# A change to a kernel

A Trainium2 kernel in raw Bass. Each change is traced through the code before it is run; then its result is given, and at the end why.

## The inputs

From the reference program:

~~~python
D_MODEL = 1024
BATCH = 1
SEQ = 1024
DEPTH = 2
N_MIXERS = 2
N_CONV_LAYERS = (DEPTH + N_MIXERS - 1) // N_MIXERS
N_MLA_LAYERS = DEPTH // N_MIXERS
CONV_WIDTH = 3
N_HEADS = 8
Q_LORA_RANK = 384
KV_LORA_RANK = 256
QK_NOPE_DIM = 128
QK_ROPE_DIM = 64
QK_HEAD_DIM = QK_NOPE_DIM + QK_ROPE_DIM
V_HEAD_DIM = 128
LATENT_DIM = Q_LORA_RANK + KV_LORA_RANK + QK_ROPE_DIM
ROPE_THETA = 10000.0
Q_BLOCK = 128
N_GROUPS = 8
EXPERTS_PER_GROUP = 8
N_EXPERTS = N_GROUPS * EXPERTS_PER_GROUP
TOP_K = 2
D_FF_EXPERT = 384
MOE_BLOCK = 128
RMS_EPS = 1e-6
MAX_POS_OFFSET = 1024
kernel_name = 'hybrid_conv_mla_hier_moe_encoder'
_drawn_inputs = setup_inputs
def setup_inputs(seed: int = 0) -> dict:
    key = jax.random.key(seed)
    ks = iter(jax.random.split(key, 32))
    f32 = jnp.float32
    def w(shape, fan_in):
        return jax.random.normal(next(ks), shape, f32) * (fan_in ** -0.5)
    def gain(shape):
        return 1.0 + 0.02 * jax.random.normal(next(ks), shape, f32)
    x = jax.random.normal(next(ks), (BATCH, SEQ, D_MODEL), f32)
    offsets = jax.random.randint(next(ks), (BATCH, 1), 0, MAX_POS_OFFSET, dtype=jnp.int32)
    positions = offsets + jnp.arange(SEQ, dtype=jnp.int32)[None, :]
    nc, nm, L = N_CONV_LAYERS, N_MLA_LAYERS, DEPTH
    return {
        'x': x,
        'positions': positions,
        'conv_norm_w': gain((nc, D_MODEL)),
        'conv_w_in': w((nc, D_MODEL, 3 * D_MODEL), D_MODEL),
        'conv_k': w((nc, CONV_WIDTH, D_MODEL), CONV_WIDTH),
        'conv_w_out': w((nc, D_MODEL, D_MODEL), D_MODEL),
        'mla_norm_w': gain((nm, D_MODEL)),
        'mla_w_down': w((nm, D_MODEL, LATENT_DIM), D_MODEL),
        'mla_q_lat_norm': gain((nm, Q_LORA_RANK)),
        'mla_kv_lat_norm': gain((nm, KV_LORA_RANK)),
        'mla_w_q_up': w((nm, Q_LORA_RANK, N_HEADS * QK_HEAD_DIM), Q_LORA_RANK),
        'mla_w_kv_up': w((nm, KV_LORA_RANK, N_HEADS * (QK_NOPE_DIM + V_HEAD_DIM)), KV_LORA_RANK),
        'mla_q_head_norm': gain((nm, QK_HEAD_DIM)),
        'mla_k_head_norm': gain((nm, QK_HEAD_DIM)),
        'mla_w_out': w((nm, N_HEADS * V_HEAD_DIM, D_MODEL), N_HEADS * V_HEAD_DIM),
        'ffn_norm_w': gain((L, D_MODEL)),
        'router_w_group': w((L, D_MODEL, N_GROUPS), D_MODEL),
        'router_b_group': 0.01 * jax.random.normal(next(ks), (L, N_GROUPS), f32),
        'router_w_expert': w((L, D_MODEL, N_EXPERTS), D_MODEL),
        'router_b_expert': 0.01 * jax.random.normal(next(ks), (L, N_EXPERTS), f32),
        'exp_w_gate': w((L, N_EXPERTS, D_MODEL, D_FF_EXPERT), D_MODEL),
        'exp_w_up': w((L, N_EXPERTS, D_MODEL, D_FF_EXPERT), D_MODEL),
        'exp_w_down': w((L, N_EXPERTS, D_FF_EXPERT, D_MODEL), D_FF_EXPERT),
    }
def setup_inputs(seed=0):
    import zlib
    import numpy as np
    out = dict(_drawn_inputs(seed))
    spreads = {}
    factors = {'mla_norm_w': 8.0,
     'mla_q_lat_norm': 8.0,
     'mla_kv_lat_norm': 8.0,
     'mla_q_head_norm': 8.0,
     'mla_k_head_norm': 8.0,
     'router_b_group': 5.728,
     'router_b_expert': 4.174}
    for name, (base, spread) in spreads.items():
        noise = np.random.default_rng([zlib.crc32(name.encode()), seed]).standard_normal(out[name].shape)
        drawn = base * np.exp(spread * noise) if base else spread * noise
        out[name] = __import__('jax').numpy.asarray(drawn.astype(out[name].dtype))
    for name, factor in factors.items():
        out[name] = (out[name] * factor).astype(out[name].dtype)
    return out
~~~

## The kernel

This version passes the check below. Parts that the changes do not touch are left out, as marked.

~~~python
from contextlib import ExitStack
import numpy as np
import concourse.bass as bass
from concourse import mybir
F32 = mybir.dt.float32
I32 = mybir.dt.int32
BF16 = mybir.dt.bfloat16
F32R = mybir.dt.float32r
ALU = mybir.AluOpType
ACT = mybir.ActivationFunctionType
X = mybir.AxisListType.X
P = 128
D, S = 1024, 1024
KD = D // P
NT = S // P
EPS = 1e-6
BANK = 512
NE, NG, EG = 64, 8, 8
NL = NG + NE
FF = 384
KF = FF // P
RANKS = 64
# ... lines 23 to 31 left out
AHEAD, DOWN_AHEAD = 2, 4
GU_SLOTS, DOWN_SLOTS = 4, 2
def wait(eng, sem, value):
    if isinstance(value, int) and value <= 0:
        return
    eng.wait_ge(sem, value)
class Chain:
    def __init__(self, eng, sem):
        self.eng, self.sem, self.base, self.n = eng, sem, 0, 0
    def at(self, base):
        self.base, self.n = base, 0
    def mark(self, ins):
        ins.then_inc(self.sem, 1)
        self.n += 1
    def sync(self, ins=None):
        if ins is not None:
            self.mark(ins)
        self.eng.wait_ge(self.sem, self.base + self.n)
class Core:
    def __init__(self, nc, ins, out, ctx):
# ... lines 52 to 62 left out
        self.logits = sb("logits", [P, NT, NL])
        self.w_router = sb("w_router", [P, KD, NL])
        self.ident = sb("ident", [P, P])
        self.before = sb("before", [P, P], BF16)
        self.ones = sb("ones", [P, P], BF16)
        self.rank_of_col = sb("rank_of_col", [P, 2, RANKS])
        self.row_plus_1 = sb("row_plus_1", [P, 1])
        self.from_last = sb("from_last", [P, EG])
        self.round_start = sb("round_start", [P, MAXR])
        self.upper_half = sb("upper_half", [P, 1])
# ... lines 73 to 76 left out
        self.norm_w = sb("norm_w", [P, 4, KD])
        self.xw = sb("xw", [P, 2, 4, 2])
        self.gather_idx = sb("gather_idx", [P, NE], I32)
        self.scatter_idx = sb("scatter_idx", [P, NE], I32)
        self.col_idx = sb("col_idx", [P, 4, 1], I32)
        self.n_rounds = sb("n_rounds", [P, 1], I32)
        self.pos_i = sb("pos_i", [P, NT], I32)
# ... lines 84 to 90 stand in the diff
        self.coded = self.typed("coded", at, [P, 2, NT, 2, NE], BF16)
# ... lines 92 to 100 stand in the diff
        self.picked = sb("picked", [P, 3, NT, EG])
        self.bias = sb("bias", [P, NL])
        self.ps = ctx.enter_context(nc.psum_tensor("ps", [P, 8, BANK], F32))
        self.h_rows = nc.dram_tensor("h_rows", [S, D], F32, kind="Internal").ap()
        self.y_rows = nc.dram_tensor("y_rows", [2 * S, D], F32, kind="Internal").ap()
    def typed(self, name, at, shape, dt, place=None):
        place = self.arena_at if place is None else place
        t = self.nc.alloc_sbuf_tensor_at(name, shape, dt, offset=place + 4 * at)
        return t[tuple(slice(None) for _ in shape)]
    def carve(self, place=None):
        at = [0]
        place = self.arena[:, 0:self.arena_words] if place is None else place
        words = place.shape[1]
        def piece(*shape):
            n = int(np.prod(shape))
            a = place[:, at[0]:at[0] + n]
            at[0] += n
            assert at[0] <= words, (at[0], words)
            if len(shape) == 2:
                a = a.rearrange("p (a b) -> p a b", b=shape[1])
            elif len(shape) == 3:
                a = a.rearrange("p (a b c) -> p a b c", b=shape[1], c=shape[2])
            elif len(shape) == 4:
                a = a.rearrange("p (a b c d) -> p a b c d", b=shape[1], c=shape[2], d=shape[3])
            return a
        piece.at = at
        return piece
def bc(ap, axis, n):
    a = ap.unsqueeze(axis)
    shape = list(a.shape)
    shape[axis] = n
    return a.broadcast_to(shape)
# ... lines 133 to 142 left out
class Norm:
    def __init__(self, c, sems, which, route, banks, logit_bank=None, split=None):
# ... lines 145 to 156 left out
        if route:
            self.logits_ready = sems("norm_logits_ready")
            self.logits_copied = sems("norm_logits_copied")
            self.route_step = sems("norm_route_step")
# ... lines 161 to 170 left out
    def dve_var(self, dve, t):
        c = self.c
        dve.wait_ge(self.squares, t + 1)
        dve.tensor_scalar(c.var[:, t:t + 1], c.sumsq[:, t:t + 1], 1.0 / D, EPS,
                          ALU.mult, ALU.add).then_inc(self.var_ready, 1)
# ... lines 176 to 192 left out
    def pe_turn(self, pe, t):
        c = self.c
        pe.wait_ge(self.rows_ready, t + 1)
        for g in range(2):
            n = 2 * t + g
            wait(pe, self.evacuated, n - 1)
# ... lines 199 to 203 left out
    def pe_turn_x(self, pe, t, g, x_added):
# ... lines 205 to 207 left out
        wait(pe, self.evacuated, n - 1)
# ... lines 209 to 213 left out
    def dve_evacuate_x(self, dve, t, g):
        c = self.c
        dve.wait_ge(self.turns, 2 * t + g + 1)
        if g == 0:
            wait(dve, self.logits_ready, t - 1)
# ... lines 219 to 232 left out
    def dve_evacuate_split(self, dve, t):
        c = self.c
        cols = slice(t * P, (t + 1) * P)
        for g in range(2):
            dve.wait_ge(self.turns, 2 * t + g + 1)
            dve.tensor_tensor(self.split[:, 0, 4 * g:4 * g + 4, cols],
                              c.ps[:, self.banks[g], :].rearrange("p (a b) -> p a b", b=P),
                              bc(c.norm_w[:, self.w, 4 * g:4 * g + 4], 2, P), ALU.mult).then_inc(self.high_ready, 1)
        for g in range(2):
            dve.wait_ge(self.high_ready, 2 * t + g + 1)
            for j in range(4):
                k = 4 * g + j
                ins = dve.scalar_tensor_tensor(out=self.split[:, 1, k, cols], in0=c.ps[:, self.banks[g], j * P:(j + 1) * P],
                                               scalar=c.norm_w[:, self.w, k:k + 1], in1=self.split[:, 0, k, cols],
                                               op0=ALU.mult, op1=ALU.subtract)
            ins.then_inc(self.evacuated, 1)
    def pe_route(self, pe, t):
        c = self.c
        wait(pe, self.logits_copied, t)
        at = (t % 2) * P
        for k in range(KD):
            if k % 4 == 0:
                pe.wait_ge(self.evacuated, 2 * t + k // 4 + 1)
            ins = pe.matmul(c.ps[:, self.logit_bank, at:at + NL], c.turned[:, t % 2, k, :],
                            c.w_router[:, k, :], start=(k == 0), stop=(k == KD - 1))
        ins.then_inc(self.logits_ready, 1)
    def act_logits(self, act, t):
        c = self.c
        act.wait_ge(self.logits_ready, t + 1)
        act.wait_ge(self.rstd_ready, t + 1)
# ... lines 263 to 278 stand in the diff
                step.sync()
        def reduce(out, a, op, wait_=True):
            step.mark(dve.tensor_reduce(out, a, X, op))
            if wait_:
# ... lines 283 to 328 stand in the diff
        self.gate_up_loaded = [self.sems(f"gate_up_loaded{i}") for i in range(GU_SLOTS)]
        self.down_loaded = [self.sems(f"down_loaded{i}") for i in range(DOWN_SLOTS)]
        self.piece = c.carve()
        words = 2 * KD * FF
        self.gate_up = [self.piece(2, KD * FF) for _ in range(2)]
        for i in range(2):
            self.gate_up.append(c.typed(f"gate_up{layer}_{i}", i * words, [P, 2, KD * FF], F32, c.hT_at))
# ... lines 336 to 346 left out
class OutProjection:
    def __init__(self, c, sems, norm, dram, yT, w_out, w_high, w_low, y_split, experts):
        self.experts = experts
        self.c, self.norm, self.dram, self.yT, self.y_split = c, norm, dram, yT, y_split
# ... lines 351 to 363 left out
    def sp_store_rows(self, sp):
# ... lines 365 to 373 left out
        for t in range(4):
            sp.wait_ge(self.norm.rows_stored[t], 16 * NT // 4)
        self.experts.load_gate_up(sp, 3, 3)
    def low_w(self, eng, h):
        for q in range(2):
            eng.wait_ge(self.w_high_ready, 2 * h + q + 1)
            ks = slice(4 * q, 4 * q + 4)
            eng.tensor_tensor(self.w_low[:, h, ks, :], self.w_out[:, h, ks, :], self.w_high[:, h, ks, :],
                              ALU.subtract).then_inc(self.w_low_ready[h], 1)
# ... lines 383 to 404 left out
    def pool_program(self, pool):
        def low_y(t):
            pool.wait_ge(self.y_high_ready, t)
            pool.tensor_tensor(self.y_split[:, t % 2, LOW], self.yT[:, :, t * P:(t + 1) * P],
                               self.y_split[:, t % 2, HIGH], ALU.subtract).then_inc(self.y_low_ready, 1)
# ... lines 410 to 415 left out
    def dve_program(self, dve):
        c = self.c
        def add(t, h):
# ... lines 419 to 421 left out
            dve.tensor_tensor(xt, xt, c.ps[:, n % 4, :], ALU.add).then_inc(self.x_added, 1)
        self.low_w(dve, 0)
        dve.wait_ge(self.products, 1)
        dve.memset(c.earlier[:, 0, :], 0.0).then_inc(self.earlier_cleared, 1)
        dve.wait_ge(self.earlier_cleared, 1)
        for t in range(NT + 1):
            if t < NT:
                add(t, 0)
            if t >= 1:
                self.norm.dve_evacuate_x(dve, t - 1, 1)
            if t < NT:
# ... lines 433 to 442 stand in the diff
            n = 2 * t + h
            wait(pe, self.x_added, n - 3)
            bank = c.ps[:, n % 4, :]
            if t == 0:
                pe.wait_ge(self.w_loaded[h], 16)
                for k in range(KD):
# ... lines 449 to 471 left out
def load_router(eng, c, layer, sem):
    eng.dma_start(c.bias[:, 0:NG], c.ins["router_b_group"][layer].partition_broadcast(P)).then_inc(sem, 16)
    eng.dma_start(c.bias[:, NG:NL], c.ins["router_b_expert"][layer].partition_broadcast(P)).then_inc(sem, 16)
# ... lines 475 to 478 left out
def conv_phase(c, experts):
# ... lines 480 to 483 left out
    piece = c.carve(c.whole_arena[:, 2 * KD * S + 6 * KD * P:])
# ... lines 485 to 491 left out
    piece = c.carve(c.rows[:, :, :].rearrange("p a d -> p (a d)"))
# ... lines 493 to 517 left out
    with nc.Block() as block:
# ... lines 519 to 552 left out
        def _(pool):
# ... lines 554 to 574 left out
            def low_part(u, j, slot):
                pool.wait_ge(w_high_ready, u + 1)
                pool.tensor_tensor(w_split[:, j, LOW, :, :], w_raw[:, slot, :, :], w_split[:, j, HIGH, :, :],
                                   ALU.subtract).then_inc(w_low_ready, 1)
# ... lines 579 to 591 left out
        def _(act):
            def high_part(pair, v):
                j, ct = v % 3, 2 * pair + v // 3
                act.wait_ge(w_raw_loaded[v % 2], 48 * pair + 16 * (v // 2 + 1))
                if j < 2:
                    wait(act, unit_used[j], ct)
                else:
                    wait(act, products, HT * ct)
# ... lines 600 to 609 left out
            def copies(pair, i, ends=False):
                ct = 2 * pair + i
                for h in range(HT):
                    n = HT * ct + h
                    act.wait_ge(products, n + 1)
                    wait(act, z_half, n - 1)
                    act.activation(gc[:, h, :], c.ps[:, 3 * h + 1, :], ACT.Copy).then_inc(g_copied, 1)
                    wait(act, y_ready, ct)
# ... lines 618 to 632 left out
        def _(dve):
# ... lines 634 to 640 left out
            dve.memset(z[:, S + 1:S + 2], 0.0).then_inc(z_edges, 1)
# ... lines 642 to 668 left out
        def _(pe):
# ... lines 670 to 673 left out
            def multiply(ct):
                for h in range(HT):
                    n = HT * ct + h
                    wait(pe, z_half, n - 1)
                    wait(pe, g_copied, 2 * (n - 1))
# ... lines 679 to 706 left out
        piece = c.carve(c.arena[:, LATENT_AT:c.arena_words])
        self.w_lat = piece(KD, LAT)
        self.rope_gain = piece(2, ROPE)
        self.piece = piece
        piece = c.carve(c.turned[:, :, :, :].rearrange("p a k m -> p (a k m)"))
# ... lines 712 to 726 left out
def moe_phase(c, layer, last, experts):
    nc, ins = c.nc, c.ins
    sems = Sems(nc, f"moe{layer}")
    piece, w_gate_up, w_down = experts.piece, experts.gate_up, experts.down
    assert LATENT_AT + KD * LAT <= piece.at[0]
    gathered = piece(2, BANK)
    xT = piece(2, 4, 2, RANKS)
    gate_up = piece(2, FF)
    silu = piece(2, KF, RANKS)
    hidden = piece(2, KF, RANKS)
    y = piece(2, BANK)
    rank = piece(2, NT)
    gates = piece(2, NT)
# ... lines 740 to 745 stand in the diff
    Y_RING = 6
    y_pair = c.arena[:, 0:Y_RING * 2 * D].rearrange("p (r k d) -> p r k d", r=Y_RING, k=2)
    gather_idx, scatter_idx, col_idx, n_rounds = c.gather_idx, c.scatter_idx, c.col_idx, c.n_rounds
    cleared = sems("cleared")
    w_gate_up_loaded, w_down_loaded = experts.gate_up_loaded, experts.down_loaded
    route_step = sems("route_step")
    exp_out = sems("exp_out")
    counted = sems("counted")
    rounds_ready = sems("rounds_ready")
    onehot_ready = sems("onehot_ready")
    idx_products = sems("idx_products")
    idx_ready = sems("idx_ready")
# ... lines 758 to 763 left out
    y_stored = sems("y_stored")
# ... lines 765 to 768 left out
    gate_up_copied = sems("gate_up_copied")
# ... lines 770 to 781 left out
    norm = None if last else Norm(c, sems, 2, False, (0, 1))
    def done(g):
        return g + 1 + AHEAD
    def free(g):
        return g + 1
# ... lines 787 to 793 left out
    with nc.Block() as block:
        @block.sync
        def _(sp):
# ... lines 797 to 807 left out
            sp.wait_ge(y_stored, count * NE + AHEAD)
# ... lines 809 to 821 left out
        def _(pool):
            pool.memset(gathered, 0.0).then_inc(cleared, 1)
            pool.sem_inc(y_stored, AHEAD)
# ... lines 825 to 827 left out
            def gather(g, e, slot, n):
                pool.wait_ge(x_turned, g + free(0))
                pool.sem_inc(gathers_begun, 1)
                pool.tensor_copy(col_idx[:, slot, :], gather_idx[:, bass.ds(e, 1)]).then_inc(pool_step, 1)
                pool.wait_ge(pool_step, n + 1)
                pool.sem_inc(gathers_begun, 1)
                pool.indirect_dma_start(gathered[:, slot, :], None, h_halves,
                                        bass.IndirectOffsetOnAxis(ap=col_idx[:, slot, :], axis=0),
                                        bounds_check=2 * S - 1, oob_is_err=False).then_inc(gather_done[slot], 16)
            def scatter(g, e, slot, n):
                pool.wait_ge(y_copied, g + done(0))
                pool.sem_inc(scatters_begun, 1)
                pool.tensor_copy(col_idx[:, 2 + slot, :], scatter_idx[:, bass.ds(e, 1)]).then_inc(pool_step, 1)
                pool.wait_ge(pool_step, n + 1)
                pool.sem_inc(scatters_begun, 1)
                pool.indirect_dma_start(y_halves, bass.IndirectOffsetOnAxis(ap=col_idx[:, 2 + slot, :], axis=0),
                                        y[:, slot, :], None,
                                        bounds_check=4 * S - 1, oob_is_err=False).then_inc(scatter_done[slot], 16)
            def complete(g, slot):
                pool.wait_ge(scatter_done[slot], g * 8 + (16 - 8 * slot))
                pool.sem_inc(y_stored, 1)
            with pool.Fori(0, count) as r:
                pool.wait_ge(idx_ready, 2 * r + 2)
                pool.sem_inc(rounds_begun, 1)
                g0, n0 = r * NE, r * (2 * NE)
# ... lines 853 to 869 left out
        def _(act):
            act.activation(c.exps[:, :, :, :], c.exps[:, :, :, :], ACT.Exp).then_inc(exp_out, 1)
            for s in (gate_up_copied, silu_ready, y_copied):
                act.sem_inc(s, AHEAD)
            count = rounds(act)
            def copy_gate_up(g, slot):
                act.wait_ge(gate_up_products, g + done(0))
                act.wait_ge(h_turned, g + free(0))
                act.activation(gate_up[:, slot, :], c.ps[:, 2 + slot, 0:FF], ACT.Copy).then_inc(gate_up_copied, 1)
            def make_silu(g, slot):
                act.wait_ge(h_turned, g + done(0))
                act.wait_ge(hidden_ready, g + free(0))
                turned = c.ps[:, 4 + slot, 0:FF].rearrange("p (j m) -> p j m", m=P)
                act.activation(silu[:, slot, :, :], turned[:, :, 0:RANKS], ACT.Silu).then_inc(silu_ready, 1)
            def copy_y(g, slot):
                act.wait_ge(y_products, g + down_done(0))
                act.wait_ge(y_stored, g + free(0))
# ... lines 887 to 891 left out
            with act.Fori(0, count) as r:
                g0 = r * NE
# ... lines 894 to 901 left out
            for t in range(NT + (2 if norm else 0)):
                if t < NT:
                    act.wait_ge(y_pair_loaded[t % Y_RING], 16 * (t // Y_RING + 1))
                    first = y_pair[:, t % Y_RING, 0, :]
                    act.activation(first, first, ACT.Copy, scale=gates[:, 0, t:t + 1]).then_inc(first_scaled, 1)
                if norm and 1 <= t < NT + 1:
                    act.wait_ge(x_added, t)
                    norm.act_squares(act, t - 1)
                if norm and t >= 2:
                    norm.act_rows(act, t - 2)
        @block.vector
        def _(dve):
            for s in (xT_ready, hidden_ready):
                dve.sem_inc(s, AHEAD)
            step = Chain(dve, route_step)
            t_ = [tiny[:, i, :] for i in range(16)]
            def tt(out, a, b, op):
                step.sync(dve.tensor_tensor(out, a, b, op))
            def red(out, a, op):
# ... lines 921 to 930 stand in the diff
            dve.tensor_copy(n_rounds[:, :], t_[0][:, 1:2]).then_inc(rounds_ready, 1)
            def make_gates():
                group, first, second = (c.picked[:, i, :, :] for i in range(3))
                of_group, of_expert = c.exps[:, 0, :, :], c.exps[:, 1, :, :]
                dve.wait_ge(exp_out, 1)
                for i, (e, pick) in enumerate(((of_group, group), (of_expert, first), (of_expert, second))):
                    tt(by_pick[:, 0, :, :], e, pick, ALU.mult)
                    red(t_[1 + i], by_pick[:, 0, :, :], ALU.add)
                for i, e in enumerate((of_group, of_expert)):
                    red(t_[4], e, ALU.add)
                    step.sync(dve.reciprocal(t_[5 + i], t_[4]))
                for i, total in enumerate((5, 6, 6)):
                    tt(t_[7 + i], t_[1 + i], t_[total], ALU.mult)
                tt(t_[10], t_[8], t_[9], ALU.add)
                step.sync(dve.reciprocal(t_[11], t_[10]))
                for k in range(2):
# ... lines 947 to 953 stand in the diff
                dve.tensor_tensor(xT[:, slot, :, :, :].rearrange("p j h m -> p (j h) m"),
                                  c.ps[:, slot, :].rearrange("p (a m) -> p a m", m=RANKS),
                                  bc(c.xw[:, layer, :, :].rearrange("p j h -> p (j h)"), 2, RANKS),
                                  ALU.mult).then_inc(xT_ready, 1)
            def expert_h(g, slot):
                dve.wait_ge(silu_ready, g + done(0))
                dve.wait_ge(y_products, g + down_done(-2))
                turned = c.ps[:, 4 + slot, 0:FF].rearrange("p (j m) -> p j m", m=P)
                dve.tensor_tensor(hidden[:, slot, :, :], silu[:, slot, :, :], turned[:, :, RANKS:P],
                                  ALU.mult).then_inc(hidden_ready, 1)
# ... lines 964 to 990 stand in the diff
                    e = pair * 2
                    for slot in range(2):
                        expert_x(g0 + e + slot + 1, 1 - slot)
                        expert_h(g0 + e + slot, slot)
                expert_x(g0 + NE - 1, 1)
                expert_h(g0 + NE - 2, 0)
                expert_h(g0 + NE - 1, 1)
            make_gates()
            dve.sem_inc(gates_ready, 1)
            def combine(t):
                dve.wait_ge(first_scaled, t + 1)
                y0, y1 = y_pair[:, t % Y_RING, 0, :], y_pair[:, t % Y_RING, 1, :]
                dve.scalar_tensor_tensor(out=y0, in0=y1, scalar=gates[:, 1, t:t + 1], in1=y0,
                                         op0=ALU.mult, op1=ALU.add).then_inc(summed, 1)
                dve.wait_ge(summed, t + 1)
                dve.tensor_tensor(c.x[:, t, :], c.x[:, t, :], y0, ALU.add).then_inc(x_added, 1)
            for t in range(NT + (3 if norm else 0)):
                if t < NT:
                    combine(t)
                if norm and 1 <= t < NT + 1:
                    norm.dve_var(dve, t - 1)
                if norm and t >= 3:
                    norm.dve_evacuate(dve, t - 3)
        @block.tensor
        def _(pe):
# ... lines 1016 to 1027 stand in the diff
                pe.wait_ge(gather_done[slot], g * 8 + (16 - 8 * slot))
                pe.wait_ge(xT_ready, g + free(0))
                rows = gathered[:, slot, :].rearrange("p (m j) -> p j m", j=4)
                for j in range(4):
                    last_ = pe.transpose(c.ps[:, slot, j * P:(j + 1) * P], rows[:, j, :], c.ident[:, :])
                last_.then_inc(x_turned, 1)
            def gate_and_up(g, slot, w_slot):
                pe.wait_ge(xT_ready, g + done(0))
                pe.wait_ge(w_gate_up_loaded[w_slot], g * 8 + (32 - 8 * w_slot))
                pe.wait_ge(gate_up_copied, g + free(0))
                for half in range(2):
                    for j in range(4):
                        for i, row in enumerate((0, RANKS)):
                            last_ = pe.matmul(c.ps[row:row + RANKS, 2 + slot, 0:FF], xT[:, slot, j, half, :],
                                              w_gate_up[w_slot][:, i, (4 * half + j) * FF:(4 * half + j + 1) * FF],
                                              start=(half + j == 0), stop=(half == 1 and j == 3))
                last_.then_inc(gate_up_products, 1)
            def turn_h(g, slot):
                pe.wait_ge(gate_up_copied, g + done(0))
                pe.wait_ge(hidden_ready, g + free(0))
                rows = gate_up[:, slot, :].rearrange("p (m j) -> p j m", j=KF)
                for j in range(KF):
                    last_ = pe.transpose(c.ps[:, 4 + slot, j * P:(j + 1) * P], rows[:, j, :], c.ident[:, :])
                last_.then_inc(h_turned, 1)
            def down(g, slot):
                pe.wait_ge(hidden_ready, g + done(0))
                pe.wait_ge(w_down_loaded[slot], g * 8 + (16 - 8 * slot))
                pe.wait_ge(y_copied, g + free(0))
                for j in range(KF):
                    for half in range(2):
                        last_ = pe.matmul(c.ps[half * RANKS:(half + 1) * RANKS, 6 + slot, :], hidden[:, slot, j, :],
                                          w_down[:, slot, j, half * BANK:(half + 1) * BANK],
# ... lines 1060 to 1071 stand in the diff
                    turn_x(g + 1, (n + 1) % 2)
                    down(g - 1, (n - 1) % 2)
                    turn_h(g, n % 2)
# ... lines 1075 to 1080 stand in the diff
                        expert(g0 + turn * GU_SLOTS + n, n)
                for e in range(NE - GU_SLOTS + 1, NE - 1):
                    expert(g0 + e, e)
                gate_and_up(g0 + NE - 1, 1, GU_SLOTS - 1)
                down(g0 + NE - 2, 0)
                turn_h(g0 + NE - 1, 1)
                down(g0 + NE - 1, 1)
            if norm:
                for t in range(NT):
                    norm.pe_turn(pe, t)
    sems.all += experts.sems.all
    sems.clear()
def attention_phase(c, experts):
    nc, ins = c.nc, c.ins
    sems = Sems(nc, "mla")
    piece = c.carve(c.whole_arena)
    latT = piece(KQ + KKV, S)
# ... lines 1098 to 1103 left out
    piece = c.carve(c.whole_arena[:, heads_at + (2 * K_SETS + 4) * S:])
# ... lines 1105 to 1180 left out
    exps = sems("exps")
# ... lines 1182 to 1187 left out
    norm = Norm(c, sems, 3, True, (5, 6), logit_bank=7)
    out_projection = OutProjection(c, sems, norm, ins["mla_w_out"][0], oT, w_out, w_out_high, w_out_low, y_split,
# ... lines 1190 to 1199 left out
    with nc.Block() as block:
# ... lines 1201 to 1219 left out
        def _(pool):
            for i in range(HR):
                pool.memset(inv_freq[:, i:i + 1], float(freqs[i])).then_inc(freq_set, 1)
# ... lines 1223 to 1228 left out
            def head_tile(p, h, par, i):
# ... lines 1230 to 1233 left out
                if i == 0:
                    wait(pool, pair_products, 4 * (h - 1))
                    pool.sem_inc(heads_begun, 1)
# ... lines 1237 to 1248 left out
        def _(act):
# ... lines 1250 to 1252 left out
            for t in range(NT + 1):
                if t < NT:
                    act.wait_ge(lat_products, 2 * t + 2)
                    wait(act, lat_var_ready, t - 1)
# ... lines 1257 to 1262 left out
                if t >= 1:
# ... lines 1264 to 1266 left out
                    wait(act, lat_turned, 2 * (u - 1))
# ... lines 1268 to 1271 left out
            def squares(p, slot):
                act.wait_ge(up_products, p + 1)
                wait(act, rows_ready, p - 1)
                wait(act, v_copied, p - 1)
# ... lines 1276 to 1280 left out
            def exp(s, slot):
                act.wait_ge(bias_ready, s + 1)
                wait(act, probs_turned[1], s - 1)
                act.activation(probs[:, slot, :], c.ps[:, 2 * slot:2 * slot + 2, :].rearrange("p a b -> p (a b)"),
                               ACT.Exp, bias=minus_max[:, slot, :], scale=SCALE,
                               accum_out=row_sum[:, slot, :]).then_inc(exps, 1)
# ... lines 1287 to 1290 left out
            def copy_probs(s, i, q):
                for g in range(2):
                    act.wait_ge(probs_turned[g], s + 1)
                    wait(act, pair_products, q - 1)
# ... lines 1295 to 1333 left out
        def _(dve):
# ... lines 1335 to 1349 left out
            for t in range(NT + 2):
                if t < NT:
                    dve.wait_ge(lat_squares, 2 * t + 2)
                    lat.mark(dve.tensor_scalar(lat_var[:, t, 0:1], lat_sumsq[:, t, 0:1], 1.0 / QL, EPS, ALU.mult, ALU.add))
                    dve.tensor_scalar(lat_var[:, t, 1:2], lat_sumsq[:, t, 1:2], 1.0 / KVL, EPS,
                                      ALU.mult, ALU.add).then_inc(lat_var_ready, 1)
                if t >= 2:
                    u = t - 2
                    for g, (k0, n) in enumerate(((0, KQ), (KQ, KKV))):
                        dve.wait_ge(lat_turned, 2 * u + g + 1)
                        dve.tensor_tensor(latT[:, k0:k0 + n, u * P:(u + 1) * P],
                                          c.ps[:, 5 + g, 0:n * P].rearrange("p (a m) -> p a m", m=P),
                                          bc(lat_gain[:, k0:k0 + n], 2, P), ALU.mult).then_inc(latT_ready, 1)
# ... lines 1363 to 1381 left out
            def find_var(p, slot, i):
                dve.wait_ge(head_squares, 2 * p + 2)
                wait(dve, head_rstd_ready, p - 1)
                dve.tensor_tensor(head_sum2[:, slot, :], head_sumsq[:, slot, :], k_rope_sumsq[:, i, :],
                                  ALU.add).then_inc(head_step, 1)
                dve.wait_ge(head_step, p + 1)
                dve.tensor_scalar(head_var[:, slot, :], head_sum2[:, slot, :], 1.0 / QD, EPS,
                                  ALU.mult, ALU.add).then_inc(head_var_ready, 1)
            def norm_rows(p, slot, i):
                dve.wait_ge(head_rstd_ready, p + 1)
                dve.wait_ge(raw_copied, p + 1)
                wait(dve, qk_turned, p - 1)
# ... lines 1394 to 1408 left out
                dve.tensor_tensor(q_rot.rearrange("p (a m) -> p a m", a=2), bc(rot[:, 1, :], 1, 2), bc(rot[:, 2, :], 1, 2),
                                  ALU.add).then_inc(rows_ready, 1)
                dve.wait_ge(rows_ready, p + 1)
            def split_qk(p, h, i, bank):
# ... lines 1413 to 1416 left out
                dve.tensor_tensor(q_high, turned[:, 0:2, :], bc(qk_gain[:, 0:2], 2, P), ALU.mult).then_inc(qk_high_ready, 1)
                dve.tensor_tensor(k_high, turned[:, 2:4, :], bc(qk_gain[:, 2:4], 2, P), ALU.mult).then_inc(qk_high_ready, 1)
# ... lines 1419 to 1426 left out
                dve.tensor_tensor(below, turned[ROPE:P, 3, :], below, ALU.subtract).then_inc(qkT_ready, 1)
# ... lines 1428 to 1434 left out
            def invert(s, slot):
                dve.wait_ge(exps, s + 1)
# ... lines 1437 to 1470 left out
        def _(pe):
            def turn_latents(t):
                pe.wait_ge(lat_scaled, min(3 * t + 4, 3 * NT))
                for g, (k0, n) in enumerate(((0, KQ), (KQ, KKV))):
                    wait(pe, latT_ready, 2 * t + g - 1)
# ... lines 1476 to 1479 left out
            for t in range(NT + 1):
                if t < NT:
                    wait(pe, lat_scaled, 3 * t - 2 if t >= 2 else 0)
# ... lines 1483 to 1490 left out
            def up(p, h, i, slot):
                wait(pe, raw_copied, p)
# ... lines 1493 to 1507 left out
            def score(s, h, par, i, slot):
                wait(pe, exps, s - 1)
# ... lines 1510 to 1521 left out
            def turn_probs(s, i, n=None):
                pe.wait_ge(probs_ready, s + 1)
                for g in range(2):
                    wait(pe, probsT_ready[1 - g], s)
# ... lines 1526 to 1532 left out
            def weigh(q, h, par, j):
# ... lines 1534 to 1536 left out
                wait(pe, pair_copied, q)
# ... lines 1538 to 1541 left out
            def step(h, i, par, first=False, ends=False):
                s = h * NT + i
                def turn_last():
# ... lines 1545 to 1547 left out
                    else:
                        wait(pe, probsT_ready[0], s - 1)
# ... lines 1550 to 1568 left out
            for p in range(NT):
                up(p, 0, p, 0)
                if p >= 1:
                    wait(pe, qkT_ready, p - 2)
# ... lines 1573 to 1613 left out
~~~

## The check

Each version is built for the chip and then run in the instruction-level simulator with its race detector on. The run must end, and the outputs must be finite and agree with the reference within bounds. A version can fail by a data race, a semaphore race, a deadlock, NaN or inf, wrong values, a read of memory that it has not written, or a refusal by the build. The simulator fills memory that was never written with NaN and refuses most reads of bytes that still belong to an earlier tile.

## Change 1, to the kernel above

~~~diff
--- before.py
+++ after.py
@@ -84,7 +84,7 @@
         self.arena_words = 28300
         self.arena_at = -(-nc.sbuf_base // 32) * 32
         self.arena = sb("arena", [P, self.arena_words])
-        self.route_words = 2900
+        self.route_words = 3196
         piece = self.carve(self.arena[:, self.arena_words - self.route_words:])
         self.chosen = piece(2, NT, NE)
         at = self.arena_words - self.route_words + 2 * NT * NE
@@ -92,9 +92,9 @@
         self.both = self.typed("both", at + 2 * NT * NE, [P, NT, NE], BF16)
         self.earlier = self.typed("earlier", at + 2 * NT * NE + NT * NE // 2, [P, NT + 1, NE], BF16)
         piece(2 * NT * NE + NT * NE // 2 + (NT + 1) * NE // 2)
-        self.route_big = piece(3, NE)
-        self.route_small = piece(8, EG)
-        self.route_tiny = piece(8)
+        self.route_big = piece(2, 2, NE)
+        self.route_small = piece(8, 2, EG)
+        self.route_tiny = piece(8, 2)
         self.whole_arena = self.arena[:, :]
         self.arena_words -= self.route_words
         self.exps = sb("exps", [P, 2, NT, EG])
@@ -263,16 +263,18 @@
         at = (t % 2) * P
         act.activation(c.logits[:, t, :], c.ps[:, self.logit_bank, at:at + NL],
                        ACT.Copy, scale=c.rstd[:, t:t + 1]).then_inc(self.logits_copied, 1)
-    def dve_route(self, dve, t, part=None):
+    def dve_route(self, dve, t):
         c = self.c
         step = Chain(dve, self.route_step)
-        step.at(t * self.ROUTE_STEPS)
-        lg = c.logits[:, t, 0:NG]
-        le = c.logits[:, t, NG:NL].rearrange("p (g j) -> p g j", j=EG)
-        big = [c.route_big[:, i, :].rearrange("p (g j) -> p g j", j=EG) for i in range(3)]
-        small = [c.route_small[:, i, :] for i in range(8)]
-        tiny = [c.route_tiny[:, i:i + 1] for i in range(8)]
-        group, first, second = (c.picked[:, i, t, :] for i in range(3))
+        step.at(t // 2 * self.ROUTE_STEPS)
+        ts = slice(t, t + 2)
+        lg = c.logits[:, ts, 0:NG]
+        le = c.logits[:, ts, NG:NL].rearrange("p t (g j) -> p t g j", j=EG)
+        big = [c.route_big[:, i, :, :].rearrange("p t (g j) -> p t g j", j=EG) for i in range(2)]
+        small = [c.route_small[:, i, :, :] for i in range(8)]
+        tiny = [c.route_tiny[:, i, :] for i in range(8)]
+        group, first, second = (c.picked[:, i, ts, :] for i in range(3))
+        bias_g, bias_e = bc(c.bias[:, 0:NG], 1, 2), c.bias[:, NG:NL].rearrange("p (g j) -> p g j", j=EG)
         def tt(out, a, b, op, wait_=True):
             step.mark(dve.tensor_tensor(out, a, b, op))
             if wait_:
@@ -283,46 +285,43 @@
                 step.sync()
         def first_largest(out, values, s, m):
             reduce(m, values, ALU.max)
-            step.sync(dve.scalar_tensor_tensor(out=s, in0=values, scalar=m, in1=c.from_last[:, :],
-                                               op0=ALU.is_equal, op1=ALU.mult))
+            tt(s, values, bc(m, 2, EG), ALU.is_equal)
+            tt(s, s, bc(c.from_last[:, :], 1, 2), ALU.mult)
             reduce(m, s, ALU.max)
-            step.sync(dve.tensor_scalar(out, s, m, None, ALU.is_equal))
-        if part != 1:
-            dve.wait_ge(self.logits_copied, t + 1)
-            wait(dve, self.route_step, t * self.ROUTE_STEPS)
-            reduce(tiny[0], lg, ALU.max, False)
-            tt(small[0], lg, c.bias[:, 0:NG], ALU.add)
-            first_largest(group, small[0], small[1], tiny[1])
-            tt(big[0], le, bc(group, 2, EG), ALU.mult, False)
-            tt(big[1], bc(group, 2, EG), c.bias[:, NG:NL].rearrange("p (g j) -> p g j", j=EG), ALU.mult)
-            reduce(small[2], big[0].rearrange("p g j -> p j g"), ALU.add, False)
-            reduce(small[3], big[1].rearrange("p g j -> p j g"), ALU.add, False)
-            step.mark(dve.tensor_scalar(c.exps[:, 0, t, :], lg, tiny[0], None, ALU.subtract))
-            step.sync()
-            tt(small[4], small[2], small[3], ALU.add, False)
-            reduce(tiny[2], small[2], ALU.max)
-            step.mark(dve.tensor_scalar(c.exps[:, 1, t, :], small[2], tiny[2], None, ALU.subtract))
-            first_largest(first, small[4], small[5], tiny[3])
-            assert step.n == self.FIRST_STEPS, step.n
-            if part == 0:
-                return
-        step.n = self.FIRST_STEPS
+            tt(out, s, bc(m, 2, EG), ALU.is_equal)
+        dve.wait_ge(self.logits_copied, t + 2)
+        wait(dve, self.route_step, t // 2 * self.ROUTE_STEPS)
+        reduce(tiny[0], lg, ALU.max, False)
+        tt(small[0], lg, bias_g, ALU.add)
+        first_largest(group, small[0], small[1], tiny[1])
+        tt(big[0], le, bc(group, 3, EG), ALU.mult, False)
+        tt(big[1], bc(group, 3, EG), bc(bias_e, 1, 2), ALU.mult)
+        reduce(small[2], big[0].rearrange("p t g j -> p t j g"), ALU.add, False)
+        reduce(small[3], big[1].rearrange("p t g j -> p t j g"), ALU.add, False)
+        tt(c.exps[:, 0, ts, :], lg, bc(tiny[0], 2, EG), ALU.subtract)
+        tt(small[4], small[2], small[3], ALU.add, False)
+        reduce(tiny[2], small[2], ALU.max)
+        tt(c.exps[:, 1, ts, :], small[2], bc(tiny[2], 2, EG), ALU.subtract, False)
+        first_largest(first, small[4], small[5], tiny[3])
         step.sync(dve.scalar_tensor_tensor(out=small[6], in0=first, scalar=-1e30, in1=small[4],
                                            op0=ALU.mult, op1=ALU.add))
         first_largest(second, small[6], small[7], tiny[4])
         for k, pick in enumerate((first, second)):
-            tt(c.chosen[:, k, t, :].rearrange("p (g j) -> p g j", j=EG), bc(group, 2, EG), bc(pick, 1, NG),
+            tt(c.chosen[:, k, ts, :].rearrange("p t (g j) -> p t g j", j=EG), bc(group, 3, EG), bc(pick, 2, NG),
                ALU.mult, False)
         step.sync()
-        tt(c.both[:, t, :], c.chosen[:, 0, t, :], c.chosen[:, 1, t, :], ALU.add, False)
+        tt(c.both[:, ts, :], c.chosen[:, 0, ts, :], c.chosen[:, 1, ts, :], ALU.add, False)
         for k in range(2):
-            step.mark(dve.tensor_scalar(c.coded[:, k, t, 0, :], c.chosen[:, k, t, :], float(k * NT + t), None, ALU.mult))
-            step.mark(dve.tensor_scalar(c.coded[:, k, t, 1, :], c.chosen[:, k, t, :], c.row_plus_1[:, 0:1], None,
+            at = 2 * (k * NT + t)
+            tiles = c.round_start[:, at:at + 4].rearrange("p (t a) -> p t a", a=2)[:, :, 0]
+            tt(c.coded[:, k, ts, 0, :], c.chosen[:, k, ts, :], bc(tiles, 2, NE), ALU.mult, False)
+            step.mark(dve.tensor_scalar(c.coded[:, k, ts, 1, :], c.chosen[:, k, ts, :], c.row_plus_1[:, 0:1], None,
                                         ALU.mult))
         step.sync()
-        tt(c.earlier[:, t + 1, :], c.earlier[:, t, :], c.both[:, t, :], ALU.add)
+        for u in (t, t + 1):
+            tt(c.earlier[:, u + 1, :], c.earlier[:, u, :], c.both[:, u, :], ALU.add)
         assert step.n == self.ROUTE_STEPS, step.n
-    ROUTE_STEPS, FIRST_STEPS = 31, 18
+    ROUTE_STEPS = 35
 class ExpertWeights:
     def __init__(self, c, layer):
         self.sems = Sems(c.nc, f"weights{layer}")
@@ -433,10 +432,8 @@
                 add(t, 1)
                 self.norm.dve_evacuate_x(dve, t, 0)
                 self.norm.dve_var(dve, t)
-            if t == NT:
-                self.norm.dve_route(dve, t - 2, 1)
-            if t >= 1:
-                self.norm.dve_route(dve, t - 1, 0 if t == NT - 1 else None)
+            if t >= 2 and t % 2 == 0:
+                self.norm.dve_route(dve, t - 2)
     def pe_program(self, pe, y_ready):
         c = self.c
         def product(t, h):
@@ -740,6 +737,7 @@
     idx_f = piece(4, NE)
     tiny = piece(16, NT)
     by_pick = piece(2, NT, EG)
+    IDX_BANK = 3
     onehot = c.typed(f"onehot{layer}", 0, [P, 2 * NT, P], BF16, c.turned_at)
     by_rank = c.typed(f"by_rank{layer}", NT * P, [P, 2 * NT * NE], F32, c.turned_at)
     chosen, coded, earlier = c.chosen, c.coded, c.earlier
@@ -921,10 +919,16 @@
                 step.sync(dve.tensor_reduce(out, a, X, op))
             tok_counts = c.ps[:, 0, :].rearrange("p (t e) -> p t e", e=NE)
             chosen_counts = by_rank.rearrange("p (k t e) -> p k t e", k=2, e=NE)
+            rank_all = rank.rearrange("p k t -> p (k t)")
+            def find_ranks(r):
+                dve.tensor_tensor(onehot, bc(rank_all, 2, P),
+                                  bc(c.rank_of_col[:, :, :].rearrange("p a b -> p (a b)"), 1, 2 * NT),
+                                  ALU.is_equal).then_inc(onehot_ready, 1)
             dve.wait_ge(counted, 1)
             tt(chosen_counts, chosen, bc(tok_counts, 1, 2), ALU.mult)
             red(rank, chosen_counts, ALU.add)
             dve.wait_ge(counted, 2)
+            find_ranks(0)
             red(t_[0][:, 0:1], c.ps[:, 1, 0:NE], ALU.max)
             step.sync(dve.tensor_scalar(idx_f[:, 0, 0:MAXR], c.round_start[:, :], t_[0][:, 0:1], None, ALU.is_lt))
             red(t_[0][:, 1:2], idx_f[:, 0, 0:MAXR], ALU.add)
@@ -947,7 +951,7 @@
                     tt(t_[12], t_[8 + k], t_[11], ALU.mult)
                     tt(gates[:, k, :], t_[12], t_[7], ALU.mult)
             count = rounds(dve)
-            PER_ROUND = 8
+            PER_ROUND = 5
             def expert_x(g, slot):
                 dve.wait_ge(x_turned, g + done(0))
                 dve.wait_ge(gate_up_products, g + free(0))
@@ -964,27 +968,18 @@
             with dve.Fori(0, count) as r:
                 in_round = Chain(dve, round_step)
                 in_round.at(r * PER_ROUND)
+                code = c.ps[:, IDX_BANK, FF:FF + NE]
                 dve.wait_ge(idx_products, r + 1)
-                rank_all = rank.rearrange("p k t -> p (k t)")
-                dve.tensor_tensor(onehot, bc(rank_all, 2, P),
-                                  bc(c.rank_of_col[:, :, :].rearrange("p a b -> p (a b)"), 1, 2 * NT),
-                                  ALU.is_equal).then_inc(onehot_ready, 1)
-                dve.wait_ge(onehot_ready, r + 1)
-                in_round.mark(dve.tensor_scalar(rank_all, rank_all, -float(RANKS), None, ALU.add))
-                dve.wait_ge(idx_products, r + 2)
-                in_round.sync(dve.tensor_copy(idx_f[:, 1, :], c.ps[:, 0, NE:2 * NE]))
-                in_round.sync(dve.scalar_tensor_tensor(out=idx_f[:, 0, :], in0=c.ps[:, 0, 0:NE], scalar=float(P),
-                                                       in1=idx_f[:, 1, :], op0=ALU.mult, op1=ALU.add))
-                code = idx_f[:, 0, :]
-                in_round.mark(dve.tensor_scalar(idx_f[:, 1, :], code, 2.0, c.upper_half[:, 0:1], ALU.mult, ALU.add))
-                in_round.mark(dve.tensor_scalar(idx_f[:, 2, :], code, 0.5, 1e6, ALU.is_lt, ALU.mult))
-                in_round.sync(dve.tensor_scalar(idx_f[:, 3, :], code, float(S) + 0.5, -2.0 * S, ALU.is_gt, ALU.mult))
-                in_round.sync(dve.tensor_tensor(idx_f[:, 1, :], idx_f[:, 1, :], idx_f[:, 2, :], ALU.add))
-                in_round.sync(dve.tensor_tensor(idx_f[:, 3, :], idx_f[:, 1, :], idx_f[:, 3, :], ALU.add))
+                in_round.mark(dve.tensor_scalar(idx_f[:, 0, :], code, 2.0, c.upper_half[:, 0:1], ALU.mult, ALU.add))
+                in_round.mark(dve.tensor_scalar(idx_f[:, 1, :], code, 0.5, 1e6, ALU.is_lt, ALU.mult))
+                in_round.sync(dve.tensor_scalar(idx_f[:, 2, :], code, float(S) + 0.5, -2.0 * S, ALU.is_gt, ALU.mult))
+                in_round.sync(dve.tensor_tensor(idx_f[:, 3, :], idx_f[:, 0, :], idx_f[:, 1, :], ALU.add))
+                dve.wait_ge(y_stored, r * NE + AHEAD)
+                dve.tensor_tensor(gather_idx[:, :], idx_f[:, 3, :], idx_f[:, 2, :], ALU.add).then_inc(idx_ready, 1)
+                dve.tensor_copy(scatter_idx[:, :], idx_f[:, 3, :]).then_inc(idx_ready, 1)
+                in_round.sync(dve.tensor_scalar(rank_all, rank_all, -float(RANKS), None, ALU.add))
                 assert in_round.n == PER_ROUND
-                dve.wait_ge(y_stored, r * NE + AHEAD)
-                dve.tensor_copy(gather_idx[:, :], idx_f[:, 3, :]).then_inc(idx_ready, 1)
-                dve.tensor_copy(scatter_idx[:, :], idx_f[:, 1, :]).then_inc(idx_ready, 1)
+                find_ranks(r + 1)
                 g0 = r * NE
                 expert_x(g0, 0)
                 with dve.Fori(0, NE // 2 - 1) as pair:
@@ -1016,12 +1011,20 @@
             for s in (x_turned, gate_up_products, h_turned):
                 pe.sem_inc(s, AHEAD)
             pe.sem_inc(y_products, DOWN_AHEAD)
-            pe.sem_inc(idx_products, 1)
             tok = c.ps[:, 0, :]
             pe.matmul(tok, c.before[:, :], c.both[:, :, :].rearrange("p t e -> p (t e)"), start=True, stop=False)
             pe.matmul(tok, c.ones[:, :], earlier[:, 0:NT, :].rearrange("p t e -> p (t e)"),
                       start=False, stop=True).then_inc(counted, 1)
             pe.matmul(c.ps[:, 1, 0:NE], c.ones[:, :], earlier[:, NT, :], start=True, stop=True).then_inc(counted, 1)
+            def index_products(r):
+                pe.wait_ge(onehot_ready, r + 1)
+                for n in range(2 * NT):
+                    for part in range(2):
+                        last_ = pe.matmul(c.ps[:, IDX_BANK, FF:FF + NE], onehot[:, n, :],
+                                          coded[:, n // NT, n % NT, part, :], start=(n + part == 0),
+                                          stop=(n == 2 * NT - 1 and part == 1))
+                last_.then_inc(idx_products, 1)
+            index_products(0)
             count = rounds(pe)
             pe.wait_ge(cleared, 1)
             def turn_x(g, slot):
@@ -1060,12 +1063,6 @@
                                           start=(j == 0), stop=(j == KF - 1))
                 last_.then_inc(y_products, 1)
             with pe.Fori(0, count) as r:
-                pe.wait_ge(onehot_ready, r + 1)
-                for n in range(2 * NT):
-                    last_ = pe.matmul(c.ps[:, 0, 0:2 * NE], onehot[:, n, :],
-                                      coded[:, n // NT, n % NT, :, :].rearrange("p a e -> p (a e)"),
-                                      start=(n == 0), stop=(n == 2 * NT - 1))
-                last_.then_inc(idx_products, 1)
                 g0 = r * NE
                 def expert(g, n):
                     gate_and_up(g, n % 2, n % GU_SLOTS)
@@ -1075,6 +1072,8 @@
                 turn_x(g0, 0)
                 gate_and_up(g0, 0, 0)
                 turn_x(g0 + 1, 1)
+                pe.wait_ge(gate_up_copied, g0 + free(1))
+                index_products(r + 1)
                 turn_h(g0, 0)
                 with pe.Fori(0, NE // GU_SLOTS - 1) as turn:
                     for n in range(1, GU_SLOTS + 1):
~~~

### Trace

1. The hunks in order.
- Allocation: `route_words` goes 2900 to 3196. `route_big` becomes [P,2,2,64], `route_small` [P,8,2,8] and `route_tiny` [P,8,2].
- `dve_route`: handles tiles t and t+1 together, with 35 increments of `route_step` per pair. It now reads `c.round_start`.
- `dve_program`: calls `dve_route(t-2)` at even t from 2.
- MoE names: `IDX_BANK = 3`.
- MoE vector: `find_ranks` fills `onehot` before the loop and again for r+1. `PER_ROUND` becomes 5, and the code is read from bank 3, columns 384:448.
- MoE tensor: the initial `sem_inc(idx_products, 1)` goes away. `index_products(0)` runs before the loop, and `index_products(r + 1)` runs inside it after a wait on `gate_up_copied`.

2. Does the route area fit? `chosen` takes 1024 words. The typed part is 1024 + 256 + 288 = 1568, for 2592 so far. The new scratch is 256 + 128 + 16 = 400, for 2992 against 3196. The typed offset is 4·(25104+1024) = 104512 bytes, a multiple of 32. `arena_words` becomes 25104. The MoE pieces are 12288 for gate/up, 6144 if the unseen down piece is 2·KF·D, and 5152 for the printed ones, so about 23584. This fits.

3. Does the area, which now starts 296 words lower, touch something live in conv or attention? Both phases carve `c.whole_arena`, and their piece lists are left out. The overlap cannot be checked from the printed lines and remains a residual risk.

4. Is `ROUTE_STEPS = 35` right? The reduce and the biased add give 2, and `first_largest` adds 5, for 7. The two big products and two reductions give 11, and the first `exps` gives 12. `small[4]`, `tiny[2]` and the second `exps` give 15. First gives 20, the mask 21, second 26, `chosen` 28, `both` 29, `coded` 33 and `earlier` 35. The assert holds, and the bases are 0, 35, 70 and 105 for t = 0, 2, 4 and 6.

5. Are the same-engine reads fenced? The Trainium skill's page on VectorE says the DRAIN does not make a same-engine read-after-write safe, so each one needs a wait.
- `big[0]` is unwaited, but the sync after `big[1]` covers both.
- `small[2]` and `small[3]` are covered by the sync of `tt(c.exps[:, 0, ts, :], ...)` before `small[4]` reads them.
- `small[4]` is covered by the sync after `tiny[2]`.
- Both `chosen` writes precede a bare `step.sync()`, and so do `both` and `coded`.
- The second `earlier` addition reads `earlier[:, t+1]`, whose writer was a waited `tt`.
No gap shows.

6. Do the shapes agree? `bc(group, 3, EG)` is [P,2,8,8] with g on axis 2. `bc(pick, 2, NG)` puts j last. `bc(m, 2, EG)` matches [P,2,8]. Ties still go through `from_last`: equality, product, maximum, equality. Every operand has at most three free dimensions, and all reductions are in float32. The results match the per-tile form.

7. Does `round_start` hold the right numbers, and enough of them? Its use `is_lt` against the count implies entry i = 64·i. For k=1, t=6, `at` = 28, so entries 28 and 30 are 1792 and 1920, which is 128·14 and 128·15. That supplies the factor `float(P)` removed later, and multiples of 128 up to 1920 are exact in bf16. The slice 28:32 needs MAXR of at least 32. MAXR and the fill of `round_start` are in left-out lines. The fill must also now precede the first routing, not just the MoE block. Nothing printed contradicts either, and nothing confirms them.

8. Can the batched routing block? At t=2 it waits `logits_copied` 2, so it needs tile 1 routed by the tensor engine, which needs `evacuated` 4. `dve_evacuate_x(dve, t - 1, 1)` precedes the call in the same iteration. The old code waited for the same value at that place. At t=8 the wait is 8, with all tiles evacuated. No cycle.

9. Handshake over `onehot`. `find_ranks(0)` raises `onehot_ready` to 1, `index_products(0)` waits for 1 and raises `idx_products` to 1, and round 0 waits for 1. Then `find_ranks(1)` gives 2, and `index_products(1)` waits for 2. In a middle round r the vector waits r+1, which means the PE has read the old `onehot`, so the overwrite is safe. The same wait orders the earlier read of `rank_all` before its decrement. The decrement is synced before the next comparison. In the last round a surplus product is made and nobody waits for it, which is harmless. The removed initial increment matches the removed `idx_products, r + 2` wait.

10. `PER_ROUND`: two marks, the sync of `idx_f[:, 2, :]`, the sync of `idx_f[:, 3, :]` and the sync of `rank_all` make 5. Scatter is 2·code + half + 1e6 if empty. Gather adds −2S where the code is above S + 0.5. Both equal the old formulas. Both index writes remain after `y_stored, r * NE + AHEAD`.

11. Bank 3 is shared with slot 1 of gate/up. Can `index_products(r+1)` collide with ACT copying expert g0−1? The added wait is `g0 + free(1)` = g0+2. With 2 initial increments, that is reached only when g0 copies have ended, the one for g0−1 included. In round 0 the value 2 is met at once and bank 3 has no ACT reader. This closes on `pe.wait_ge(gate_up_copied, g0 + free(1))`, whose value `turn_h` of expert g0−1 has already waited for.

12. Can it collide with the vector engine's code reads? PE has already passed `gate_and_up(g0, 0)`, which waits for `xT_ready` of g0. The vector raises that in `expert_x(g0, 0)`, after the synced code reads. Ordered.

13. Can the code reads of round r+1 meet PE or ACT on bank 3? The vector leaves round r after `expert_h(g0 + NE - 1, 1)`, which waits for the last silu. That follows the last h turn, the last `gate_up_copied` and the last gate/up product. The next bank 3 writer needs `xT_ready` after the reads. No overlap.

14. Do the 31 or so gate/up groups between the write and the read destroy the code? They write columns 0:384 only. Their start flags clear bits over the bank but not data, as the Trainium skill's PSUM page says. `index_products` itself opens no group while another is open. Its first matmul alone has start, all 32 matmuls cover 128 partitions × 64 columns, and 448 is below 512.

15. Is the code sum right? For each column and expert at most one (tile, row) matches. Part 0 adds 128·tile and part 1 adds row+1, which is the old value. Empty entries are 0 and go to 1e6, as before.

16. Does `onehot` in `c.turned` meet the closing norm? No: this norm's `dve_evacuate` writes `c.hT`, not `c.turned`. Its bank 0 is no longer used for indices.

17. Weighing. No printed line gives a fault. What is left is unseen: MAXR against 32 (a build refusal), the time `round_start` is filled, and the area moved down by 296 words. The riskiest new access is the shared bank 3, closed by the `gate_up_copied` waits and by the `xT_ready` chain. The forecast is a pass.

Verdict before the run: it passes the check (chance of passing: 77 in 100).

### Result

The version passed the check. It also gave the right result on a Trainium2 chip.

## Why change 1 passed

A near version was refused by the build:

~~~text
AssertionError: SBUF tensor coded_49 offset=218416 not aligned to 32
  line 1610, in kernel: build_trunk(nc, aps, out)
  line 1590, in build_trunk: c = Core(nc, ins, out, ctx)
  line 91, in __init__: self.coded = self.typed("coded", at, [P, 2, NT, 2, NE], BF16)
  line 108, in typed: t = self.nc.alloc_sbuf_tensor_at(name, shape, dt, offset=place + 4 * at)
~~~

From that version to this one:

~~~diff
--- before.py
+++ after.py
@@ -85,5 +85,5 @@
         self.arena_at = -(-nc.sbuf_base // 32) * 32
         self.arena = sb("arena", [P, self.arena_words])
-        self.route_words = 3200
+        self.route_words = 3196
         piece = self.carve(self.arena[:, self.arena_words - self.route_words:])
         self.chosen = piece(2, NT, NE)
~~~

The place most easily broken is `self.route_words = 3196`, because it sets where `coded` starts. `typed` passes `offset=place + 4 * at`, and `at` is `arena_words - route_words + 2 * NT * NE`.

With 3196, `at` is 28300 − 3196 + 1024 = 26128 words, or 104512 bytes, which is 3266 · 32. `arena_at` is rounded up to a multiple of 32, so the sum is aligned. `both` and `earlier` lie 4096 and 5120 bytes further and stay aligned.

With 3200, `at` is 26124 words, or 104496 bytes, 16 past a multiple of 32. The message's 218416 minus that gives a base of 113920, which is 3560 · 32, so the arena was aligned and the constant was at fault. The passing offset on that base is 218432. The deciding rule, an offset divisible by 32, comes from the message. The Trainium skill's SBUF page asks only for element alignment, which 218416 meets for bf16, so this is a builder's check.

The scratch needs 2992 words, so both constants have room. In the run itself, `pe.wait_ge(gate_up_copied, g0 + free(1))` asks again for the value that `turn_h` of expert g0−1 has already waited for; either wait keeps the index matmuls off bank 3 while ACT copies from it. The vector engine's code reads precede its increment of `xT_ready` for g0. No run without that wait is shown.

The trace in hindsight. The forecast was right. Step 2 decided the point the near version broke: it formed 4·(25104+1024) = 104512 and tested it against 32, though it left the rounded `arena_at` unsaid. Steps 11 to 13 closed the sharing of bank 3.

Step 14 is only approximate in "31 or so gate/up groups": slot 1 takes experts 1, 3 to 63, so the gate/up products of 32 experts fall on bank 3 between the write in one round and the read in the next. Its conclusion stands.

Steps 3 and 7 rested on left-out lines. The pass settles, for these inputs, that MAXR and the filling of `round_start` suffice and that the lowered area harms nothing live.

To carry over. When a change resizes a region whose start is computed back from the end of an arena, compute the byte offset of each typed tensor in it and test it against the builder's 32-byte alignment, besides checking that the pieces fit.
